# A change to a kernel

A Trainium2 kernel in Tile. Each change is traced through the code before it is run; then its result is given, and at the end why.

## The inputs

From the reference program:

~~~python
D_MODEL = 1024
BATCH = 1
SEQ = 512
DEPTH = 2
CTX_LEN = 256
GRID_W = 64
HEAD_DIM = 64
ROPE_THETA = 10000.0
QBLK = 128
EPS = 1e-6
A_HEADS = (D_MODEL // 2) // HEAD_DIM
A_KV_HEADS = A_HEADS // 4
A_WIDTH = A_HEADS * HEAD_DIM
B_WIDTH = D_MODEL - A_WIDTH
CONV_WIDTH = 31
AB_IN = A_WIDTH + 2 * A_KV_HEADS * HEAD_DIM + 2 * B_WIDTH
C_HEADS = (D_MODEL // 2) // HEAD_DIM
C_KV_HEADS = C_HEADS // 4
C_WIDTH = C_HEADS * HEAD_DIM
WINDOW = 128
D_WIDTH = D_MODEL - C_WIDTH
POOL_SIZES = (2, 4, 8, 16)
POOL_GROUP_WIDTH = D_WIDTH // len(POOL_SIZES)
CD_IN = C_WIDTH + 2 * C_KV_HEADS * HEAD_DIM + D_WIDTH
N_EXPERT_GROUPS = 4
EXPERTS_PER_GROUP = 8
N_EXPERTS = N_EXPERT_GROUPS * EXPERTS_PER_GROUP
TOP_K_INNER = 2
D_EXPERT = D_MODEL // 2
MOE_BLOCK = 128
kernel_name = 'hybrid_dit_gqa_conformer_swa_pool_hmoe'
~~~

The reference program's inputs, by name, type and shape:

~~~text
x: float32 [1, 512, 1024]
c: float32 [1, 1024]
ctx: float32 [1, 256, 1024]
c_ctx: float32 [1024]
mod_w: float32 [2, 1024, 6144]
mod_b: float32 [2, 6144]
ln1_g: float32 [2, 1024]
ln2_g: float32 [2, 1024]
w_in_ab: float32 [1, 1024, 1792]
w_out_ab: float32 [1, 1024, 1024]
q_norm_a: float32 [1, 64]
k_norm_a: float32 [1, 64]
conv_w: float32 [1, 31, 512]
conv_b: float32 [1, 512]
conv_ln_g: float32 [1, 512]
conv_ln_b: float32 [1, 512]
w_in_cd: float32 [1, 1024, 1280]
w_out_cd: float32 [1, 1024, 1024]
q_norm_c: float32 [1, 64]
k_norm_c: float32 [1, 64]
sink_c: float32 [1, 8]
pool_w: float32 [1, 4, 128, 128]
pool_scale: float32 [1, 512]
rt_grp_w: float32 [2, 1024, 4]
rt_grp_b: float32 [2, 4]
rt_exp_w: float32 [2, 1024, 32]
rt_exp_b: float32 [2, 32]
ex_gate: float32 [2, 32, 1024, 512]
ex_up: float32 [2, 32, 1024, 512]
ex_down: float32 [2, 32, 512, 1024]
~~~

## The kernel

This version passes the check below. Parts that the changes do not touch are left out, as marked.

~~~python
from contextlib import ExitStack
import concourse.bass as bass
import concourse.tile as tile
from concourse import mybir
from concourse._compat import with_exitstack
F32 = mybir.dt.float32
F32R = mybir.dt.float32r
BF = mybir.dt.bfloat16
I32 = mybir.dt.int32
AF = mybir.ActivationFunctionType
OP = mybir.AluOpType
AX = mybir.AxisListType
# ... lines 13 to 16 left out
D = 1024
KT = D // 128
NX, NC = 512, 256
XT, CT = NX // 128, NC // 128
NTK = NX + NC
TT = XT + CT
EPS = 1e-6
NE, NG, EPG, FE = 32, 4, 8, 512
# ... lines 25 to 34 left out
PAGE = 1024
# ... lines 36 to 49 left out
def hybrid_dit_kernel(ctx: ExitStack, tc: tile.TileContext, a, out, dbg=None):
# ... lines 51 to 55 left out
    keep = ctx.enter_context(tc.tile_pool(name="keep", bufs=1))
# ... lines 57 to 65 left out
    class Pages:
# ... lines 67 to 70 left out
        def drop(self, pool):
            assert not any(p[0] is pool for _, p in self.held.values())
            self.free = [p for p in self.free if p[0] is not pool]
        def new(self, name, dt=F32, shape=(128, PAGE), pools=None):
            fit = [i for i, p in enumerate(self.free) if pools is None or p[0] in pools]
            i = next((i for i in fit if self.free[i][0] is self.first), fit[0])
            pool, tag = place = self.free.pop(i)
            t = pool.tile(list(shape), dt, tag=tag, name=name, bufs=1)
            self.held[id(t)] = (t, place)
            return t
        def done(self, tiles):
            for t in tiles:
                self.free.append(self.held.pop(id(t))[1])
    pages = Pages()
    pages.add(keep, "R", 16)
    def load(src, n=4, pools=None, queue=nc.sync):
        w = [pages.new("w", pools=pools) for _ in range(n)]
        for i in range(n):
            queue.dma_start(w[i], src[i])
# ... lines 90 to 93 left out
    def x_tiles(*ts):
        if 0 in ts:
            xa = keep.tile([128, XT, D], F32, tag="X0", name="X0", bufs=1)
            Xs.update((t, xa[:, t, :]) for t in range(XT))
        for t in range(XT, TT):
            if t in ts:
                Xs[t] = keep.tile([128, D], F32, tag=f"X{t}", name=f"X{t}", bufs=1)
# ... lines 101 to 106 left out
    identb = keep.tile([128, 128], BF, name="identb")
    trib = keep.tile([128, 128], BF, name="trib")
    onesb = keep.tile([128, 128], BF, name="onesb")
    maskb = keep.tile([128, 2, 128], BF, name="maskb")
# ... lines 111 to 128 left out
    def gemv(l, ch, w):
# ... lines 130 to 135 left out
        pages.done(w)
# ... lines 137 to 151 left out
    rowD = [{n: dram.tile([2, D], F32, name=f"row{n}{l}") for n in ("g1", "A2", "B2", "g2")} for l in range(2)]
# ... lines 153 to 168 left out
    def row_bcast(l, name, r, dst):
        nc.sync.dma_start(dst, rowD[l][name][r:r + 1, :].to_broadcast([128, D]))
# ... lines 171 to 180 left out
    def rstd_of(work, src, junk):
        return rpow(work, square_sum(work, src, junk), 1, 1.0 / D)
    class Split:
# ... lines 184 to 189 left out
        def high(self, t):
            hi = pages.new("wh", F32R)
            nc.scalar.activation(hi, t, AF.Copy)
            self.parts[0].append(hi)
        def low(self, t, eng=nc.vector):
            lo = pages.new("wl", F32R)
            eng.tensor_tensor(lo, t, self.parts[0][len(self.parts[1])].bitcast(F32), OP.subtract)
            self.parts[1].append(lo)
            pages.done([t])
        def __call__(self, p, k, o, n):
            per = PAGE // self.width
            o += k % per * self.width
            return self.parts[p][k // per][:, o:o + n]
        def done(self):
            for p in self.parts:
                pages.done(p)
# ... lines 206 to 222 left out
    def qk_norm(l, t, ps, withq, v, work, room=None, fill=lambda n: None):
# ... lines 224 to 226 left out
        if room is None:
# ... lines 228 to 231 left out
        else:
            qn, W = room[0][:, 0:640], (room[1], room[2], room[2][:, 0:512])
# ... lines 234 to 271 left out
    def qk_trans(t, parts, QS, KS):
        qs, ks = parts
        pq = []
        if qs is not None:
# ... lines 276 to 284 left out
    class Attention:
        def __init__(self, l, work, units, QS, KS, v, oT, extra, between=lambda i: None):
# ... lines 287 to 322 left out
        def out(self, j, t):
            if t // 2 not in self.oT:
                self.oT[t // 2] = pages.new("oT", shape=(128, 2, 4, 128))
# ... lines 326 to 394 left out
    hD = [dram.tile([NTK, D], F32, name=f"hD{l}") for l in range(2)]
    xD = dram.tile([NTK * 2, 512], F32, name="xD")
    A2s = [None, None]
    class OutProj:
        def __init__(self, l, work, tiles, wo, feat, pre_a, pre_b, after_products, router, more):
# ... lines 400 to 403 left out
            for r in range(1 - l, -1, -1):
                for name in ("g1", "A2", "B2")[:3 - 2 * l]:
                    b = self.b[name, r] = pages.new(name) if r else work.tile([128, D], F32, name=f"{name}b")
# ... lines 407 to 409 left out
            for i in range(nt):
# ... lines 411 to 413 left out
                if p is not None:
# ... lines 415 to 422 left out
                if p is not None:
# ... lines 424 to 428 left out
                if p is not None:
# ... lines 430 to 432 left out
                    if p == TT - 1:
                        pages.done(b for (n, r), b in self.b.items() if r)
# ... lines 435 to 440 left out
                pages.done([self.f[s][1]])
            q, p = tiles[-2:]
            self.chain_a(p, S[p])
            router.ranks(q)
            self.chain_b(p, S[p])
            router.places(q)
            self.rows_a(p, S[p], nc.vector)
            self.rows_b(p, S[p])
            self.chain_c(p, S[p])
            router.select(p)
            router.ranks(p)
            router.places(p)
            router.finish()
        def parts(self, t):
            fh = self.work.tile([128, KT, 128], F32R, tag="fh", name="fh", bufs=2)
            fl = pages.new("fl", F32R, (128, KT, 128))
            self.f[t] = fh, fl
            o = 0
            for src in self.feat(t):
                n = src.shape[1]
                nc.scalar.activation(fh[:, o:o + n, :], src, AF.Copy)
                nc.vector.tensor_tensor(fl[:, o:o + n, :], src, fh[:, o:o + n, :].bitcast(F32), OP.subtract)
                o += n
        def mm(self, t, s, k0, k1):
            f = self.f[t]
            for k in range(k0, k1):
                for c, (x, p) in enumerate(((0, 0), (0, 1), (1, 0))):
                    for h in range(2):
                        nc.tensor.matmul(s["ps"][:, h * 512:(h + 1) * 512], f[x][:, k, :], self.wo[h](p, k, 0, 512),
                                         start=(k == 0 and c == 0), stop=(k == KT - 1 and c == 2))
        def chain_a(self, t, s):
            work, r = self.work, 0 if t < XT else 1
            tmp = s["tmp"] = work.tile([128, D], F32, tag="otmp", name="otmp", bufs=1)
            for h in range(2):
                c = slice(h * 512, (h + 1) * 512)
                nc.vector.tensor_tensor(tmp[:, c], s["ps"][:, c], self.b["g1", r][:, c], OP.mult)
                nc.vector.tensor_tensor(X(t)[:, c], X(t)[:, c], tmp[:, c], OP.add)
        def chain_b(self, t, s):
            r = 0 if t < XT else 1
            hT = s["hT"] = self.work.tile([128, KT, 128], F32, tag="h2T", name="h2T", bufs=1)
            for h in range(2):
                tp = sm("h2p")
                for i in range(4):
                    k = h * 4 + i
                    nc.tensor.transpose(tp[:, i * 128:(i + 1) * 128], X(t)[:, k * 128:(k + 1) * 128], ident)
                for i in range(4):
                    k = h * 4 + i
                    src, g = tp[:, i * 128:(i + 1) * 128], A2s[self.l][:, k, r:r + 1]
                    if h:
                        nc.vector.tensor_scalar(hT[:, k, :], src, g, None, op0=OP.mult)
                    else:
                        nc.scalar.activation(hT[:, k, :], src, AF.Copy, scale=g)
            s["rs"] = rstd_of(self.work, X(t), s["tmp"])
        def chain_c(self, t, s):
            lg = sm("lg")
            for k in range(KT):
                nc.tensor.matmul(lg[:, 0:36], s["hT"][:, k, :], rw[self.l][:, k, :], start=(k == 0), stop=(k == KT - 1))
# ... lines 498 to 504 stand in the diff
            x2 = s["x2"]
            if self.l == 0:
                nc.scalar.dma_start(xD[2 * t * 128:2 * (t + 1) * 128, :].rearrange("(p c) n -> p (c n)", c=2), X(t))
                nc.vector.scalar_tensor_tensor(x2, x2, s["rs"][:, 0:1], self.b["B2", 0 if t < XT else 1], OP.mult, OP.add)
            else:
                nc.scalar.activation(x2, X(t), AF.Copy, scale=s["rs"][:, 0:1])
            nc.scalar.dma_start(hD[self.l][tok(t), :], x2)
    def modulate_T(l, r, h, ps, dst):
        for i in range(4):
            k = h * 4 + i
            src = ps[:, i * 128:(i + 1) * 128]
            g, b = A2s[l][:, k, r:r + 1], modT[:, l, 24 + k, r:r + 1]
            if i % 2:
                nc.vector.tensor_scalar(dst[:, k, :], src, g, b, op0=OP.mult, op1=OP.add)
            else:
                nc.scalar.activation(dst[:, k, :], src, AF.Identity, bias=b, scale=g)
    def proj(ps, h, tk, w, o, n, ks=range(KT)):
        for k in ks:
            for c, (x, p) in enumerate(((0, 0), (0, 1), (1, 0))):
                nc.tensor.matmul(ps[:, o:o + n], h(x, k, tk), w(p, k, 0, n), start=(k == 0 and c == 0),
                                 stop=(k == KT - 1 and c == 2))
    nc.vector.memset(silu_c, 0.0)
    nc.sync.dma_start(cc, a["cc"].rearrange("p (k r) -> p k r", r=2))
    nc.sync.dma_start(mbT, a["mod_bT"].rearrange("p (l j) -> p l j", l=2))
    nc.sync.dma_start(lnT, a["lnT"].rearrange("p (i l k) -> p i l k", i=2, l=2))
    nc.scalar.activation(silu_c[:, :, 0:2], cc, AF.Silu)
    nc.gpsimd.memset(mhalf, -0.5)
    nc.gpsimd.memset(zeros, 0.0)
    nc.vector.memset(onesb, 1.0)
    rw = {}
    def router(l):
        rw[l] = keep.tile([128, KT, 36], F32, tag="rw", name="rw", bufs=1)
        nc.sync.dma_start(rw[l], a["rt_w"][:, l * KT * 36:(l + 1) * KT * 36].rearrange("p (k n) -> p k n", k=KT))
    def small_params():
        nc.sync.dma_start(convp, a["conv_p"].rearrange("p (c n) -> p c n", c=4))
        nc.sync.dma_start(gains, a["qk_g"].rearrange("(o l) n -> o l n", o=1).to_broadcast([128, 4, 64]))
        nc.sync.dma_start(rbias, a["rt_b"].rearrange("(o l) n -> o l n", o=1).to_broadcast([2, 2, 36]))
        router(0)
        nc.sync.dma_start(sinks, a["sink"].to_broadcast([128, 8]))
        nc.sync.dma_start(plsc, a["pool_s"])
    def small_tables(tri):
        nc.vector.tensor_copy(identb, ident)
        nc.vector.tensor_copy(trib, tri[:, 0:128])
        nc.vector.tensor_copy(maskb[:, 0, :], tri[:, 128:256])
        nc.vector.tensor_copy(maskb[:, 1, :], tri[:, 256:384])
        nc.vector.tensor_scalar(gains[:, 0::2, :], gains[:, 0::2, :], 0.125, None, op0=OP.mult)
    def col0(t):
        return t * 128 if t < XT else NX + SEP + (t - XT) * 128
    class Conv:
        def __init__(self, work, glu, acc):
            self.work, self.glu, self.acc = work, glu, acc
            self.v, self.p, self.part, self.started = [], [], {}, set()
        def add(self, ct):
            acc, glu, w = self.acc[:, ct, :], self.glu, lambda i: convp[:, ct, i:i + 1]
            def first():
# ... lines 560 to 588 left out
    def products_done(wo, feats, then):
        for k in range(4):
            for w in wo:
                pages.done([part[k] for part in w.parts])
        pages.done(feats)
        then()
    def mixer_ab(more, after_products):
        with pool_of("m0") as m0:
            pages.add(m0, "M", 4)
            acc = m0.tile([128, 4 * CW], F32, name="acc")
            xn = [pages.new("xn") for _ in range(3)] + [acc[:, i * D:(i + 1) * D] for i in range(3)]
# ... lines 600 to 621 left out
            with pool_of("m0r", "right") as mr, pool_of("m0h") as mh:
                hi = mh.tile([128, KT, NTK], F32R, name="hi")
# ... lines 624 to 626 left out
                with pool_of("m0a") as work:
                    last_q, KS = mixer_ab_in(work, xn, hi, v, glu, conv)
                with pool_of("m0b") as work:
# ... lines 630 to 634 left out
                    wo = mixer_ab_att(work, lambda t: hi[:, :, tok(t)], KS, v, oT, conv, last_q, last)
            slot = more()
            with pool_of("m0c") as work:
                def feat(t):
                    return oT[t // 2][:, t % 2], acc[:, :, col0(t):col0(t) + 128]
                OutProj(0, work, tiles, wo, feat, lambda t: ln_a(t, work, "yn", 1), ln_b,
                        lambda: products_done(wo, oT.values(), after_products), slot.router(work), lambda: slot.ahead(spare=2))
# ... lines 642 to 645 left out
    def mixer_ab_in(work, xn, hi, v, glu, conv):
# ... lines 647 to 649 left out
        def h(x, k, tk):
            return lows[k][:, tk] if x else hi[:, k, tk]
# ... lines 652 to 678 left out
        def conv_k(k):
            p = tps[k]
            hf = work.tile([128, NTK], F32, tag="W", name="hf", bufs=2)
            if k == 7:
                pages.done(xn[0:3])
                lows.append(pages.new("l7", F32R, (128, NTK)))
            for r, (o, n) in enumerate(((0, NX), (NX, NC))):
                nc.scalar.activation(hf[:, o:o + n], p[r][:, 0:n], AF.Identity, bias=modT[:, 0, k, r:r + 1], scale=A[:, k, r:r + 1])
            nc.vector.tensor_copy(hi[:, k, :], hf)
            eng = nc.gpsimd if k % 2 else nc.vector
            eng.tensor_tensor(lows[k], hf, hi[:, k, :].bitcast(F32), OP.subtract)
# ... lines 690 to 733 left out
        for ct in range(1, 4):
# ... lines 735 to 741 left out
            if ct == 2:
                w0.done()
# ... lines 744 to 758 left out
        w1.done()
# ... lines 760 to 764 left out
        for i in range(TT):
# ... lines 766 to 777 left out
            if i == TT - 1:
                wq.done()
                wkv.done()
                pages.done(lows[7:])
# ... lines 782 to 784 left out
            room = rooms[i] = [pages.new("room") for _ in range(3)] if i > 3 else None
            Q[i] = qk_norm(0, seq[i], P[i], True, v, work, room, lambda n: conv.fill(n))
            if i > 1:
                qk_trans(seq[i - 2], Q[i - 2], lambda t: hi[:, :, tok(t)], la)
# ... lines 789 to 795 left out
        def last(i):
            qk_trans(seq[i], Q[i], lambda t: hi[:, :, tok(t)], la)
            pages.done(rooms[i])
        return [lambda i=i: last(i) for i in (4, 5)], la
    mods = []
    def mixer_ab_att(work, QS, KS, v, oT, conv, last_q, last):
# ... lines 802 to 814 left out
        def extra(i):
# ... lines 816 to 823 left out
            if i % 2 == 0 and n < len(jobs):
# ... lines 825 to 831 left out
                if n >= len(jobs) - 2:
                    hh = n - len(jobs) + 2
                    wo[hh] = Split(raw[hh], 512)
                    st.extend((wo[hh], t) for t in raw[hh])
# ... lines 836 to 866 left out
    class Router:
        def __init__(self, l, nt, pool):
            self.l, self.nt = l, nt
            self.LG = pool.tile([128, nt, 36], F32, name="LG")
            self.O = pool.tile([128, 2 * nt, NE], BF, name="O")
            self.sums = pool.tile([128, NE], BF, name="sums")
# ... lines 873 to 875 left out
            self.cnt = pool.tile([128, NE], F32, name="cnt")
# ... lines 877 to 879 left out
        def select(self, t):
# ... lines 881 to 896 left out
            rhs = self.rhs = self.work.tile([128, 2, 3, NE], BF, tag="r_rhs", name="rhs", bufs=1)
# ... lines 898 to 902 left out
        def ranks(self, t):
            O2 = self.O[:, 2 * t:2 * t + 2, :]
            pr = sm("pr")[:, :2 * NE].rearrange("p (s e) -> p s e", e=NE)
            nc.tensor.matmul(pr, trib, O2, start=True, stop=False)
            if self.begun:
                nc.tensor.matmul(pr, onesb, self.sums[:, None, :].to_broadcast([128, 2, NE]), start=False, stop=False)
            nc.tensor.matmul(pr[:, 1, :], onesb, O2[:, 0, :], start=False, stop=True)
            rk = self.temp(2 * NE, "rk").rearrange("p (s e) -> p s e", e=NE)
            nc.vector.tensor_tensor(rk, pr, O2, OP.mult)
            rank = self.rank[:, 2 * t:2 * t + 2]
            nc.vector.tensor_reduce(rank, rk, AX.X, OP.add)
            self.eq = self.work.tile([128, 2, 256], BF, tag="r_eq", name="eq", bufs=1)
            for k in range(2):
                nc.vector.tensor_scalar(self.eq[:, k, :], C("iota"), rank[:, k:k + 1], None, op0=OP.is_equal)
            if self.begun:
                nc.gpsimd.tensor_tensor(self.sums, self.sums, O2[:, 0, :], OP.add)
                nc.gpsimd.tensor_tensor(self.sums, self.sums, O2[:, 1, :], OP.add)
            else:
                nc.gpsimd.tensor_tensor(self.sums, O2[:, 0, :], O2[:, 1, :], OP.add)
        def places(self, t):
            pg = sm("pg")[:, :6 * NE]
            for b in range(2):
                for k in range(2):
                    nc.tensor.matmul(pg[:, b * 96:(b + 1) * 96], self.eq[:, k, b * 128:(b + 1) * 128],
                                     self.rhs[:, k].rearrange("p c e -> p (c e)"), start=(k == 0), stop=(k == 1))
            val = self.val.rearrange("p b c e -> p (b c e)")
            if self.begun:
                nc.vector.tensor_tensor(val, val, pg, OP.add)
            else:
                nc.vector.tensor_copy(val, pg)
            self.begun = True
        def finish(self):
            val, T = self.val, self.temp
            tk = T(2 * NE, "tk").rearrange("p (b e) -> p b e", b=2)
            nc.vector.scalar_tensor_tensor(tk, val[:, :, 1, :], 128.0, val[:, :, 0, :], OP.mult, OP.add)
            for q in range(2):
                src = tk[q * 64:(q + 1) * 64].rearrange("p b (g q i) -> p b g q i", g=2, q=2)[:, :, :, q, :]
                nc.vector.tensor_scalar(gidx[q * 64:(q + 1) * 64].rearrange("p b (g i) -> p b g i", g=2), src,
                                        8192.0, None, op0=OP.add)
            pc = sm("pc")
            nc.tensor.matmul(pc[:, :NE], onesb, self.sums, start=True, stop=True)
            nc.vector.tensor_copy(self.cnt, pc[:, :NE])
            cv = self.cnt.rearrange("p (g q i) -> p g q i", g=2, q=2)
            nc.vector.tensor_tensor(cntp.rearrange("p (g i) -> p g i", g=2), cv[:, :, 0, :], cv[:, :, 1, :], OP.max)
            nc.vector.tensor_copy(cnti, self.cnt)
            if self.l == 0:
                nc.vector.tensor_scalar(sidx, tk, 2.0, C("half16k"), op0=OP.mult, op1=OP.add)
        def weights(self, work):
            nt, gl = self.nt, self.LG[:, :, 0:4]
            T = lambda shape, name: work.tile([128] + shape, F32, name=name)
            gm, gd, gs, d, ex = T([nt], "wgm"), T([nt, 4], "wgd"), T([nt], "wgs"), T([nt], "wd"), T([nt], "wex")
            nc.vector.tensor_reduce(gm, gl, AX.X, OP.max)
            nc.vector.tensor_tensor(gd, gl, gm[:, :, None].to_broadcast([128, nt, 4]), OP.subtract)
            nc.vector.tensor_tensor(d, self.m[:, 1, :], self.m[:, 0, :], OP.subtract)
            nc.scalar.activation(gd, gd, AF.Exp)
            nc.scalar.activation(ex, d, AF.Exp)
            nc.vector.tensor_reduce(gs, gd, AX.X, OP.add)
# ... lines 960 to 966 stand in the diff
                it = work.tile([128, nt * 128], I32, tag="ys", name="iotai", bufs=1)
                nc.gpsimd.iota(it, pattern=[[1, nt * 128]], base=0, channel_multiplier=0)
                nc.gpsimd.tensor_copy(self.iota, it)
                self.tokp = pool.tile([128, 2, NE // 2], F32, name="tokp")
                nc.vector.tensor_copy(self.tokp, gidx)
            self.tok = pool.tile([128, 2, NE], F32, name="tok")
            nc.vector.scalar_tensor_tensor(self.tok, val[:, :, 1, :], 128.0, val[:, :, 0, :], OP.mult, OP.add)
            nc.vector.tensor_scalar(self.tok, self.tok, 8192.0, None, op0=OP.add)
            wp = work.tile([128, 2 * nt, 3], BF, name="wparts")
            left, w = work.tile([128, 2 * nt], F32, name="wleft"), wt[:, :nt, :].rearrange("p t k -> p (t k)")
            for i in range(3):
                nc.vector.tensor_copy(wp[:, :, i], w)
# ... lines 979 to 990 stand in the diff
                                     ow[:, i].rearrange("p c e -> p (c e)"), start=(i == 0), stop=(i == 2 * nt - 1))
            self.ws = pool.tile([128, 2, NE], F32, name="ws")
            for b in range(2):
                nc.vector.tensor_copy(self.ws[:, b, :], ps[b][:, :NE])
                for i in (1, 2):
                    nc.vector.tensor_tensor(self.ws[:, b, :], self.ws[:, b, :], ps[b][:, i * NE:(i + 1) * NE], OP.add)
            if self.l == 0:
                self.wc = self.split(pool, self.ws, self.tok, "wc")
        def split(self, pool, w, tok, name):
            c = pool.tile(list(w.shape), F32, name=name)
            nc.vector.scalar_tensor_tensor(c, tok, float(NX), w, OP.is_ge, OP.mult)
            nc.vector.tensor_tensor(w, w, c, OP.subtract)
            return c
    order = [g * EPG + i for i in range(EPG) for g in range(NG)]
    def when(count, engines, body):
        c = nc.values_load(count, engines=engines, min_val=0, max_val=2 * NTK,
                           skip_runtime_bounds_check_because="a count of at most two assignments a token")
        with tc.If(c > BLK):
            body()
    def moe(run):
        l, nt = run.l, run.nt
        with pool_of(f"moe{l}") as pool:
            pages.add(pool, "S", NS[l])
            run.pools.append(pool)
            r = run.route
            run.ahead(FIRST[1])
            run.buffers(pool)
            dump(f"LG{l}", r.LG.rearrange("p t n -> p (t n)"))
            dump(f"cnt{l}", cnti)
            with pool_of(f"moew{l}") as run.wp:
                run.main()
            pages.drop(pool)
    TAIL = NE - 3
    class Experts:
        def __init__(self, l, nt, pools):
            self.l, self.nt, self.ntok, self.g2b, self.pools = l, nt, nt * 128, [], pools
            self.W, self.stores, self.hl = {}, [], {}
            self.queue = [(0, 0), (0, 1)]
            for n in range(1, NE):
                chunks = [(n, 0), (n, 1), (n - 1, 2)]
                self.queue += chunks[2:] + chunks[:2] if n == NE - 1 else chunks
            self.queue = [(n, i, p) for n, i in self.queue + [(NE - 1, 2)] for p in range(4)]
        def router(self, work):
            self.route.work = work
            return self.route
        def ahead(self, most=None, spare=0, queue=nc.sync):
            while self.queue and most != 0 and len(pages.free) > spare and any(p[0] in self.pools for p in pages.free):
                n, i, p = self.queue.pop(0)
                t = pages.new("w", pools=self.pools)
                self.W.setdefault((n, i), []).append(t)
                queue.dma_start(t, a["ex"][self.l, order[n], i, p])
                most = most and most - 1
        def used(self, *chunks):
            for c in chunks:
                pages.done(self.W.pop(c))
            self.ahead()
        def buffers(self, pool):
# ... lines 1048 to 1050 left out
            self.Xg = [[pool.tile([128, D], F32, name=f"Xg{b}{i}") for i in range(n)] for b, n in ((0, 3), (1, 1))]
            for t in self.Xg[0] + self.Xg[1]:
                nc.scalar.activation(t, zeros.to_broadcast([128, D]), AF.Copy)
            for ps in (self.gu, self.yy):
                nc.scalar.activation(ps.rearrange("p b n -> p (b n)"), zeros.to_broadcast([128, D]), AF.Copy)
# ... lines 1056 to 1059 left out
        def scatter(self, n, b):
            e, r = order[n], self.route
# ... lines 1062 to 1069 left out
        def times_gate(self, b, w, wc, place=None):
            place = b if place is None else place
            ys = self.wp.tile([128, 512], F32, tag=f"ys{place}", name="ys", bufs=(3, 1)[place])
            nc.scalar.activation(ys, self.g2b[0][:, 0:512], AF.Copy, scale=w)
            nc.vector.scalar_tensor_tensor(ys, self.g2b[0][:, 512:D], wc, ys, OP.mult, OP.add)
# ... lines 1075 to 1086 left out
        def result(self, n, yy):
            e, rows = order[n], slice(n % 2 * 64, (n % 2 + 1) * 64)
            ys = self.wp.tile([128, D], F32, tag="ys", name="ys", bufs=1)
            for c in range(2):
                self.scaled(ys[rows, c * 512:(c + 1) * 512], yy, self.route.ws[:, 0, e:e + 1], c)
            return ys
        def parts(self, n, ys):
            if n == NE - 2:
                self.hl[n // 2] = [pages.new(nm, F32R) for nm in ("hi", "lo")]
            elif n % 2 == 0:
                self.hl[n // 2] = [self.wp.tile([128, D], F32R, tag=nm, name=nm, bufs=1) for nm in ("hi", "lo")]
            hi, lo = self.hl[n // 2]
            rows, eng = slice(n % 2 * 64, (n % 2 + 1) * 64), nc.vector if n >= TAIL else nc.gpsimd
            for c in (slice(0, 512), slice(512, D)) if n >= TAIL else (slice(0, D),):
                nc.scalar.activation(hi[rows, c], ys[rows, c], AF.Copy)
                eng.tensor_tensor(lo[rows, c], ys[rows, c], hi[rows, c].bitcast(F32), OP.subtract)
        def onehot(self, tk):
            oh = self.wp.tile([128, self.ntok], F32R, tag="oh", name="oh", bufs=1)
            nc.vector.tensor_scalar(oh, self.route.iota, tk, None, op0=OP.is_equal)
            return oh
        def pair_onehot(self, m):
            c = (m % 2) * 8 + m // 2
            return self.onehot(self.route.tokp[:, 0, c:c + 1])
        def combine(self, m, oh, then=None):
            for c in range(2):
                for t in range(self.nt):
# ... lines 1113 to 1115 left out
                    if then and t % 3 == 1:
                        x, y = X(t)[:, c * 512:(c + 1) * 512], self.wp.tile([128, D], F32, tag="ys", name="ys", bufs=1)[:, 0:512]
# ... lines 1118 to 1123 left out
        def block(self, b, w, tk):
            hi, lo = (self.wp.tile([128, 512], F32R, tag=nm, name=nm, bufs=1) for nm in ("bhi", "blo"))
            ys = self.wp.tile([128, D], F32, tag="ys", name="ys", bufs=1)[:, 0:512]
# ... lines 1127 to 1129 left out
            nc.scalar.activation(hi, ys, AF.Copy)
            nc.gpsimd.tensor_tensor(lo, ys, hi.bitcast(F32), OP.subtract)
            for t in range(self.nt):
                for c in range(2):
                    rows = slice(c * 64, (c + 1) * 64)
                    ps = sm("cmb")
                    for i, y in enumerate((hi, lo)):
                        nc.tensor.matmul(ps, oh[rows, tok(t)], y[rows], start=(i == 0), stop=(i == 1))
                    self.add(t, c, ps)
        def transposed(self, src, b, n):
            xt = self.wp.tile([128, KT, 128], F32, tag=f"xt{b}", name=f"xt{b}", bufs=n)
# ... lines 1141 to 1159 left out
        def hidden(self, nb, tag="hh"):
            sg = self.wp.tile([128, 2, 256], F32, tag="sg", name="sg", bufs=1)
            hh = self.wp.tile([128, 2, 256], F32, tag=tag, name="hh", bufs=1)
            nc.scalar.activation(sg[:, :nb], self.gu[:, :nb, 0:256], AF.Silu)
            nc.vector.tensor_tensor(hh[:, :nb], sg[:, :nb], self.gu[:, :nb, 256:512], OP.mult)
            return hh
        def hidden_T(self, n, hh, nb):
            ps = sm("htp")
            for b in range(nb):
                for c in range(2):
                    nc.tensor.transpose(ps[:, (2 * b + c) * 128:(2 * b + c + 1) * 128], hh[:, b, c * 128:(c + 1) * 128], ident)
            if self.l == 1 and n > TAIL:
                t = pages.new("ht")[:, 0:512].rearrange("p (b c g n) -> p b c g n", b=2, c=2, g=2)
            else:
                t = self.wp.tile([128, 2, 2, 2, 64], F32, tag="ht", name="ht", bufs=1 + self.l)
            nc.vector.tensor_copy(t[:, :nb].rearrange("p b c g n -> p (b c g n)"), ps[:, :nb * 256])
            return t
        def mm_down(self, yy, b, t, w):
            for f in range(4):
                for c in range(2):
                    nc.tensor.matmul(yy[c * 64:(c + 1) * 64], t[:, b, f % 2, f // 2, :],
                                     w[f][:, c * 512:(c + 1) * 512], start=(f == 0), stop=(f == 3))
        def main(self):
            W, Xg = self.W, self.Xg
            xT, hT, oh = {}, {}, {}
            NP = NE // 2
            def pair_col(t, m):
                c = (m % 2) * 8 + m // 2
                return t[:, c:c + 1]
            def gather0(m):
                self.gather(Xg[0][m % 3], pair_col(gidx[:, 0], m))
            def gather1(m):
                c = (m % 2) * 8 + m // 2
                when(cntp[0:1, c:c + 1], [POOL], lambda: self.gather(Xg[1][0], pair_col(gidx[:, 1], m)))
            def trans(m, b):
                xT[m, b] = self.transposed(Xg[b][m % 3 if b == 0 else 0], b, 2 - b)
            def down(n, then=lambda: None):
                t, e = hT[n], order[n]
                yy = self.yy[:, 0, :] if self.l == 0 or n < TAIL else sm("yy")
                self.mm_down(yy, 0, t, W[n, 2])
                then()
                if self.l == 0:
                    when(cnti[0:1, e:e + 1], [PE], lambda: self.mm_down(self.yy[:, 1, :], 1, t, W[n, 2]))
                    self.used((n, 2))
                    self.scatter(n, 0)()
                    when(cnti[0:1, e:e + 1], [POOL], self.scatter(n, 1))
                    return
                m = n // 2 - (n < TAIL)
                if n and (n % 2 == 0 and n < TAIL or n in (TAIL, NE - 1)):
                    oh[m] = self.pair_onehot(m)
                if n == NE - 2:
                    self.combine(m - 1, oh.pop(m - 1))
                ys = self.result(n, yy)
                if m in oh and n < TAIL:
                    self.combine(m, oh.pop(m))
                self.parts(n, ys)
                if n < TAIL:
                    when(cnti[0:1, e:e + 1], COMPUTE, lambda: second(n))
                    self.used((n, 2))
            def second(n):
                e, r = order[n], self.route
                self.mm_down(self.yy[:, 1, :], 1, hT[n], W[n, 2])
                self.block(1, r.ws[:, 1, e:e + 1], r.tok[:, 1, e:e + 1])
            def rest():
                self.rest(self.wp, over, self.route.O, self.route.rank, self.nt)
            def second_rest():
                for n in range(TAIL, NE):
                    second(n)
                rest()
            gather0(0)
# ... lines 1230 to 1239 stand in the diff
            for n in range(NE):
                m, e = n // 2, order[n]
                w = W[n, 0] + W[n, 1]
                if n == NE - 1:
                    down(n - 1)
                    if self.l == 0:
                        rest()
                self.mm_gate_up(0, xT[m, 0], n % 2, w)
                when(cnti[0:1, e:e + 1], [PE], lambda: self.mm_gate_up(1, xT[m, 1], n % 2, w))
                self.used((n, 0), (n, 1))
# ... lines 1250 to 1255 stand in the diff
                    if m + 3 < NP:
                        gather0(m + 3)
                    if m + 2 < NP:
                        gather1(m + 2)
                def turn():
                    hT[n] = self.hidden_T(n, hh, 2)
                if 0 < n < NE - 1:
                    down(n - 1, turn if self.l else lambda: None)
                if n == 0 or n == NE - 1 or self.l == 0:
                    turn()
            if self.l == 1:
                when(self.tail[0:1], COMPUTE + SP_ONLY, second_rest)
            down(NE - 1)
            if self.l == 0:
                pages.done(self.g2b)
                next_weights(1, 2)
                return
            def store(t, c):
                c = slice(c * 512, (c + 1) * 512)
                nc.sync.dma_start(out[t * 128:(t + 1) * 128, c], X(t)[:, c])
            self.combine(NP - 1, oh.pop(NP - 1), store)
        def gates(self):
            t = pages.new("g2b", pools=[keep])
            self.g2b = [t]
            if self.l == 1:
                row_bcast(1, "g2", 0, t)
                return
            for r in range(2):
                for c in range(2):
                    src = rowD[0]["g2"][r:r + 1, c * 512:(c + 1) * 512]
                    nc.sync.dma_start(t[c * 64:(c + 1) * 64, r * 512:(r + 1) * 512], src.to_broadcast([64, 512]))
        def overflow(self, rp, cnt):
            nlev = (self.ntok - 2 * BLK) // BLK
            over = rp.tile([128, NE, nlev], F32, name="over")
            nc.vector.tensor_tensor(over, cnt[:, :, None].to_broadcast([128, NE, nlev]),
                                    C("lev")[:, None, :nlev].to_broadcast([128, NE, nlev]), OP.is_gt)
            self.nblk = rp.tile([128, NE], F32, name="nblk")
            nc.vector.tensor_reduce(self.nblk, over, AX.X, OP.add)
            tot = rp.tile([128, 1], F32, name="tot")
            nc.vector.tensor_reduce(tot, self.nblk, AX.X, OP.add)
            toti = rp.tile([128, 1], I32, name="toti")
            nc.vector.tensor_copy(toti, tot)
            if self.l == 1:
                self.tail = rp.tile([128, 1], I32, name="tail")
                nc.vector.tensor_scalar(tot, tot, float(2 * BLK), None, op0=OP.mult)
                for n in range(TAIL, NE):
                    nc.vector.tensor_tensor(tot, tot, cnt[:, order[n]:order[n] + 1], OP.max)
                nc.vector.tensor_copy(self.tail, tot)
            return toti
        def rest(self, rp, toti, O, rank, nt):
            l, ns, nblk, Xr = self.l, 2 * nt, self.nblk, self.Xg[0][0]
            W = [pages.new("w") for _ in range(12)]
            nrest = nc.values_load(toti[0:1, 0:1], min_val=0, max_val=MAXOVF,
                                   skip_runtime_bounds_check_because="24 blocks of 64 hold all the assignments")
            with tc.If(nrest > 0):
# ... lines 1311 to 1321 left out
                cmp = rp.tile([128, MAXOVF, NE], BF, name="cmp", **spare)
# ... lines 1323 to 1331 left out
                slot = rp.tile([128, ns], F32, name="slot")
# ... lines 1333 to 1349 left out
                with tc.For_i(0, nrest, 1) as i:
# ... lines 1351 to 1371 left out
                    t = self.hidden_T(0, self.hidden(1, ("hhr", "hh")[l]), 1)
# ... lines 1373 to 1375 left out
                    else:
                        wc = self.route.split(rp, rf[:, 2:3], rf[:, 1:2], "wcr")
# ... lines 1378 to 1380 left out
            pages.done(W)
    PAD = 8
    def mixer_cd(more, after_products):
        with pool_of("m1") as m1:
            Qs = {}
            def QS(t):
                if t not in Qs:
                    Qs[t] = pages.new("QS1", F32R, (128, 8, 128), [keep, m1])
# ... lines 1389 to 1409 left out
    def mixer_cd_in(m1, mk, work, QS, KS, v, us):
# ... lines 1411 to 1419 left out
        def rows(t):
            y = Y[t] = [pages.new("y", pools=[keep, m1] if t in seq[:2] else None) for _ in range(2)]
            ss = square_sum(mk, X(t), y[1])
            def normed():
                rs = rpow(mk, ss, 1, 1.0 / D)
# ... lines 1425 to 1428 left out
        def trans(t):
# ... lines 1430 to 1439 left out
            hi = pages.new("hi", F32R, (128, KT, 128), pools)
            pages.done(y[0:1])
            lo = pages.new("lo", F32R, (128, KT, 128), pools)
            for g in range(2):
# ... lines 1444 to 1451 left out
                nc.vector.tensor_copy(hi[:, ks, :], hf[:, ks, :])
                nc.vector.tensor_tensor(lo[:, ks, :], hf[:, ks, :], hi[:, ks, :].bitcast(F32), OP.subtract)
            pages.done(y[1:2])
            Y[t] = hi, lo
# ... lines 1456 to 1481 left out
        pages.first = work
# ... lines 1483 to 1490 left out
        for i, t in enumerate(seq):
# ... lines 1492 to 1506 left out
            pages.done(Y.pop(t))
# ... lines 1508 to 1517 left out
        for w in (wkv, wq, wu):
            w.done()
# ... lines 1520 to 1545 left out
    def mixer_cd_att(work, QS, KS, v, us, oT, uT, last):
# ... lines 1547 to 1557 left out
        def extra(i):
# ... lines 1559 to 1567 left out
            if i % 4 == 3:
                pages.done([QS(i // 4)])
            if 0 <= n < len(jobs):
# ... lines 1571 to 1579 left out
                if n >= len(jobs) - 2:
                    hh = n - len(jobs) + 2
                    wo[hh] = Split(raw[hh], 512)
                    st.extend((wo[hh], t) for t in raw[hh])
# ... lines 1584 to 1587 left out
        def pool(g):
            mean = pool_sum(work, g, us, POOLS[g])
            def mix(q):
                py = sm("py")
                nc.tensor.matmul(py, pw[:, g, :], q, start=True, stop=True)
                if g % 2 == 0:
                    uT.append(pages.new("uT", shape=(128, 2, NX)))
# ... lines 1595 to 1613 left out
    def extra_slot(l):
        gp = right[0].enter_context(pool_of(f"route{l}", "right"))
        p = right[1].enter_context(pool_of(f"x4{l}", "right"))
        pages.add(p, "T", NT[l])
        nt = TT if l == 0 else XT
        run = Experts(l, nt, [keep, p])
        run.route = Router(l, nt, gp)
        run.ahead(spare=(5, 2)[l])
# ... lines 1622 to 1626 left out
    def before_experts():
        run = runs[-1]
        run.ahead(G1)
        run.gates()
        run.ahead(FIRST[0])
    def close_slot():
        for t in list(pages.held.values()):
            if t[1][0] is runs[-1].pools[1]:
                pages.done([t[0]])
# ... lines 1636 to 1644 left out
def constants():
# ... lines 1646 to 1670 left out
    for w in POOLS:
        lo = np.clip(t - w // 2, 0, NX)
        hi = np.clip(t - w // 2 + w, 0, NX)
        v = (f(1.0) / (hi - lo).astype(f))
# ... lines 1675 to 1677 left out
def layouts(i):
    import numpy as np
    i = {k: np.asarray(v) for k, v in i.items()}
    def rows(w, n=D):
        s = w.shape
        return np.swapaxes(w.reshape(*s[:-2], s[-2] // 128, 128, s[-1]), -3, -2)
    def paged(w):
        s = w.shape[:w.ndim - 2]
        s = s[:s.index(128)] if 128 in s else s
        return np.swapaxes(w.reshape(*s, 128, -1, PAGE), -3, -2)
# ... lines 1688 to 1703 left out
    ug = np.stack([u.reshape(D, 4, 128), g.reshape(D, 4, 128)], 2).reshape(D, 2, 512)
    w4 = np.zeros((4, 4, 128, PAGE), wa.dtype)
# ... lines 1706 to 1709 left out
    w3 = np.zeros((3, 4, 128, PAGE), wc.dtype)
# ... lines 1711 to 1715 left out
    att = wo[:, :512].reshape(2, 2, 4, 64, D).transpose(0, 2, 1, 3, 4).reshape(2, 512, D)
# ... lines 1717 to 1733 left out
    ex = ex.reshape(2, NE, 3, 4, 128, PAGE)
# ... lines 1735 to 1737 left out
def kernel(**inputs):
# ... lines 1739 to 1748 left out
    out = nc.dram_tensor("out_0_dram", (NX, D), _mybir.dt.float32, kind="ExternalOutput").ap()
# ... lines 1750 to 1752 left out
    return r.results[0]["out_0_dram"].reshape(1, NX, D)
~~~

## The check

Each version is built for the chip and then run in the instruction-level simulator with its race detector on. The run must end, and the outputs must be finite and agree with the reference within bounds. A version can fail by a data race, a semaphore race, a deadlock, NaN or inf, wrong values, a read of memory that it has not written, or a refusal by the build. The simulator fills memory that was never written with NaN and refuses most reads of bytes that still belong to an earlier tile. Tile gives a tile its slot at its first write; tiles of one tag take their slots in the order in which the code first writes them, while other ready work may be reordered; a deadlock over slots is found when the kernel is built.

## Change 1, to the kernel above

~~~diff
--- before.py
+++ after.py
@@ -498,7 +498,7 @@
             nc.vector.scalar_tensor_tensor(self.router.LG[:, t, :], lg[:, 0:36], s["rs"][:, 0:1],
                                            lbias[:, 0 if t < XT else 1, :], OP.mult, OP.add)
         def rows_a(self, t, s, eng):
-            s["x2"] = self.work.tile([128, D], F32, tag="x2", name="x2", bufs=1)
+            s["x2"] = self.work.tile([128, D], F32, tag="x2", name="x2", bufs=1) if eng is nc.gpsimd else s["tmp"]
             if self.l == 0:
                 eng.tensor_tensor(s["x2"], X(t), self.b["A2", 0 if t < XT else 1], OP.mult)
         def rows_b(self, t, s):
@@ -960,7 +960,7 @@
             nc.vector.scalar_tensor_tensor(d, ex, 1.0, gs, OP.add, OP.mult)
             nc.vector.reciprocal(wt[:, :nt, 0], d)
             nc.vector.tensor_tensor(wt[:, :nt, 1], wt[:, :nt, 0], ex, OP.mult)
-        def slots(self, pool, work):
+        def slots(self, pool, work, room):
             nt, val = self.nt, self.val
             if self.l == 1:
                 self.iota = pool.tile([128, nt * 128], F32, name="iotaf")
@@ -979,12 +979,12 @@
                 if i < 2:
                     nc.vector.tensor_tensor(left, w, wp[:, :, i], OP.subtract)
                     w = left
-            ow = work.tile([128, 2 * nt, 3, NE], BF, tag=("xt1", "hi")[self.l], name="ow", bufs=1)
+            ow = room[:, 512:512 + nt * 6 * NE].rearrange("p (s c e) -> p s c e", c=3, e=NE)
             nc.vector.tensor_tensor(ow, self.O[:, :, None, :].to_broadcast([128, 2 * nt, 3, NE]),
                                     wp[:, :, :, None].to_broadcast([128, 2 * nt, 3, NE]), OP.mult)
             ps = [sm("wps")[:, :3 * NE] for _ in range(2)]
             for i in range(2 * nt):
-                eq = work.tile([128, 256], BF, name="eqf", bufs=1, tag=("sg", "hh")[i % 2])
+                eq = room[:, i % 2 * 256:i % 2 * 256 + 256]
                 nc.vector.tensor_scalar(eq, C("iota"), self.rank[:, i:i + 1], None, op0=OP.is_equal)
                 for b in range(2):
                     nc.tensor.matmul(ps[b], eq[:, b * 128:(b + 1) * 128],
@@ -1230,10 +1230,8 @@
             gather1(0)
             gather0(1)
             gather0(2)
-            self.ahead(queue=nc.gpsimd)
-            self.route.weights(self.wp)
-            over = self.overflow(self.pool, self.route.cnt)
-            self.route.slots(self.pool, self.wp)
+            room = pages.new("slots", BF, (128, 2 * PAGE))
+            self.ahead()
             trans(0, 0)
             trans(0, 1)
             gather1(1)
@@ -1250,6 +1248,11 @@
                 if n == NE - 1 and self.l == 0:
                     next_weights(0, 2)
                 hh = self.hidden(2)
+                if n == 0:
+                    self.route.weights(self.wp)
+                    over = self.overflow(self.pool, self.route.cnt)
+                    self.route.slots(self.pool, self.wp, room)
+                    pages.done([room])
                 if n % 2 and m + 1 < NP:
                     trans(m + 1, 0)
                     trans(m + 1, 1)
~~~

### Trace

1. The diff, hunk by hunk.
 - `rows_a`: `s["x2"]` is the "x2" tile only when `eng is nc.gpsimd`; otherwise it is `s["tmp"]`, tag "otmp", [128, 1024] F32, bufs=1.
 - `slots` gains the parameter `room`.
 - `ow` moves from tag "xt1"/"hi" to `room[:, 512:512 + nt*6*NE]`; `eq` moves from tags "sg"/"hh" to `room[:, 0:256]` and `room[:, 256:512]`.
 - `main`, before the loop: a BF page `room` is taken, `ahead` goes to the sync queue, and `weights`, `overflow` and `slots` leave this place.
 - `main`, trip n=0: those three calls run after `self.hidden(2)`, then `pages.done([room])`.

2. `rows_a` in the tail. The order is `chain_a(p)`, `chain_b(p)`, `router.places(q)`, `rows_a(p, S[p], nc.vector)`, `rows_b`. Does anything still need `tmp` when it becomes x2? `chain_a` writes the product into it and adds it to X. `chain_b` ends with `rstd_of(self.work, X(t), s["tmp"])`, where it is only the junk output. `rs` is a separate result. So nothing printed reads the old contents after `rows_a`. At l=0 `eng.tensor_tensor(s["x2"], X(t), b["A2"])` overwrites all 1024 columns, then `scalar_tensor_tensor(x2, x2, rs, B2)` updates in place and the scalar DMA stores it. The shape is that of the old x2.

3. At l=1 `rows_a` writes nothing, and `rows_b` writes x2 in full with `nc.scalar.activation(x2, X(t), AF.Copy, scale=rs)`. This write on ScalarE follows the junk pass into the same tile, and the scale reads `rs`, which follows the junk pass. It is the same tile object, so its access history carries the WAW edge. No unwritten column reaches `hD`.

4. Can the "otmp" slot jam? The next "otmp" tile would wait for the DMA out of `tmp`. In the tail p is the last tile, and no later `chain_a` is printed. Inside the loop the engine passed to `rows_a` stands in left-out lines. A `nc.gpsimd` call keeps the old tile. A vector call placed before `chain_b` would be harmed by the junk write, but no printed line shows one. The place closes on the printed tail only.

5. `room` in bytes. `(128, 2 * PAGE)` BF is 2048 × 2 = 4096 bytes a partition; a normal page is 1024 × 4 = 4096. They are equal, so the page tag does not grow. `ow` at nt=6: 6·6·32 = 1152 elements, columns 512 to 1663. At nt=4: 768, columns 512 to 1279. Both stay under 2048. The view (s c e) with c=3, e=32 gives s = 1152/96 = 12 = 2·nt, and 768/96 = 8 = 2·nt. The two eq halves, 0–255 and 256–511, do not meet `ow`.

6. The eq trips. i=0 writes columns 0–255 and two matmuls read its 128-column halves. i=1 uses 256–511. i=2 writes 0–255 again after the i=0 matmuls: a WAR between VectorE and TensorE inside one tile. The separate tiles used to give this through slot release; now it comes from the tile access history, which tracks RAW, WAR and WAW. The last trip, i=11 (or 7), uses 256–511. Each matmul reads `ow[:, i]`, 96 contiguous columns written before the loop. Both operands are bf16 in SBUF and both outputs are PSUM tiles as before.

7. Is a page free when `room` is taken? `fit[0]` would fail on an empty list. "R" holds 16, `gates` takes one, and "S" adds NS[l] just before `run.ahead(FIRST[1])`, whose limit can leave pages over. NS and FIRST are left out. The old call at this very point drained whatever was free with no limit and is useful only if pages remained; no printed line shows exhaustion.

8. Does one page less starve the weights? `self.queue` runs (0,0),(0,1),(1,0),(1,1),(0,2). At n=0 eight pages are needed. `used((0,0),(0,1))` returns eight and calls `ahead`. By `down(0)` in n=1, (1,0),(1,1),(0,2) must have been loaded: with the first eight freed, (1,0),(1,1),(0,2) are 12 pages even if all are live at once. "R" alone less g2b and `room` gives 14, with the T and S pages on top. At n=1 `room` is back in `free` before the next `used`. Middle and end trips hold the same page count as before. `pages.drop(pool)` finds `room` already returned.

9. Does the page tag form a cycle? `room` is first written by VectorE at n=0, on a page whose earlier occupant was already done. The next occupant is a weight load issued by a later `ahead`, so it waits for the wps matmuls of n=0. Those depend on router results and on weights loaded earlier on the sync queue, never on that load. `self.ahead()` on sync loads into pages whose users came earlier in the code. No cycle appears.

10. Moved names. Who reads `ws`, `wc`, `tok`, `tokp`, `iota`, `over`, `nblk` or `tail` first? The n=0 lines before the move are `mm_gate_up`, `used` and `hidden`; from the printed lines these take xT, w and `gu`. `down(0)`, with `scatter` or `result`, comes at n=1. `second` and `pair_onehot` come later still. `rest` reads `over` through a closure of `main`, assigned at n=0. `wt` is written in `weights` before `slots` copies it. The bodies of `transposed`, `gather`, `mm_gate_up` are left out, but their printed arguments name none of these.

11. Inputs of the moved calls: LG, O, rank, val, cnt and m live with the router. `gidx` is only read by the gathers, so `tokp` gets the same values. `ranks` and `places` of this layer have ended, and the next layer's Router is built later. Nothing printed overwrites them during n=0.

12. Tags and PSUM. `hidden` at n=0 now writes "sg" and "hh" first, without the eqf tiles in between. `turn()` reads `hh` after `slots`; `slots` no longer allocates that tag, so `hh` stays live safely. This would have been a trap had eq kept "hh". `iotai` takes "ys" before `result` does at n=1, and its copy to `iota` ends it. The two "wps" tiles are allocated together, after the transposes and before `sm("htp")`; no other sm tile is held across them. `gu` is already accumulated, and wps are other tiles; the Trainium skill's PSUM page makes the hazard bank and quadrant sharing, which two live tiles never do under Tile.

13. Weighing. The riskiest new access is the eq half rewritten in `room` while older matmuls may still read it; access tracking of the one tile closes it. The remaining uncertainty is the free-page count with unseen constants, and the unseen `rows_a` calls. No fault follows from the printed lines, so a pass is expected.

Verdict before the run: it passes the check (chance of passing: 85 in 100).

### Result

The version passed the check.

## Why change 1 passed

A near version deadlocked:

~~~text
DeadlockException: Deadlock detected!
Tile ow_4489 (needed by I-4490, InstTensorTensor from kernel.py::983) is waiting for a slot of tag 'xt1' of pool 'moew0' (bufs=1); all of that tag's slots are held by xt1_4385.
Tile w_4598 (needed by I-4599, InstDMACopy from kernel.py::1041) is waiting for a slot of tag 'R3' of pool 'keep' (bufs=1); all of that tag's slots are held by w_4171.
If the tiles on a line above must be live at the same time, raise bufs= for their tag or give some of them another tag.
  line 1751, in kernel: with _tile.TileContext(nc) as tc:
~~~

From that version to this one:

~~~diff
--- before.py
+++ after.py
@@ -961,5 +961,5 @@
             nc.vector.reciprocal(wt[:, :nt, 0], d)
             nc.vector.tensor_tensor(wt[:, :nt, 1], wt[:, :nt, 0], ex, OP.mult)
-        def slots(self, pool, work):
+        def slots(self, pool, work, room):
             nt, val = self.nt, self.val
             if self.l == 1:
@@ -980,10 +980,10 @@
                     nc.vector.tensor_tensor(left, w, wp[:, :, i], OP.subtract)
                     w = left
-            ow = work.tile([128, 2 * nt, 3, NE], BF, tag=("xt1", "hi")[self.l], name="ow", bufs=1)
+            ow = room[:, 512:512 + nt * 6 * NE].rearrange("p (s c e) -> p s c e", c=3, e=NE)
             nc.vector.tensor_tensor(ow, self.O[:, :, None, :].to_broadcast([128, 2 * nt, 3, NE]),
                                     wp[:, :, :, None].to_broadcast([128, 2 * nt, 3, NE]), OP.mult)
             ps = [sm("wps")[:, :3 * NE] for _ in range(2)]
             for i in range(2 * nt):
-                eq = work.tile([128, 256], BF, name="eqf", bufs=1, tag=("sg", "hh")[i % 2])
+                eq = room[:, i % 2 * 256:i % 2 * 256 + 256]
                 nc.vector.tensor_scalar(eq, C("iota"), self.rank[:, i:i + 1], None, op0=OP.is_equal)
                 for b in range(2):
@@ -1231,4 +1231,5 @@
             gather0(1)
             gather0(2)
+            room = pages.new("slots", BF, (128, 2 * PAGE))
             self.ahead()
             trans(0, 0)
@@ -1245,11 +1246,12 @@
                 when(cnti[0:1, e:e + 1], [PE], lambda: self.mm_gate_up(1, xT[m, 1], n % 2, w))
                 self.used((n, 0), (n, 1))
+                if n == NE - 1 and self.l == 0:
+                    next_weights(0, 2)
+                hh = self.hidden(2)
                 if n == 0:
                     self.route.weights(self.wp)
                     over = self.overflow(self.pool, self.route.cnt)
-                    self.route.slots(self.pool, self.wp)
-                if n == NE - 1 and self.l == 0:
-                    next_weights(0, 2)
-                hh = self.hidden(2)
+                    self.route.slots(self.pool, self.wp, room)
+                    pages.done([room])
                 if n % 2 and m + 1 < NP:
                     trans(m + 1, 0)
~~~

The place most likely to break was `ow`. `trans(0, 1)` stores its result in tag "xt1", whose bufs is `2 - b` = 1. That tile, `xT[0, 1]`, is read in trip 0 and again in trip 1 by `mm_gate_up(1, xT[m, 1], n % 2, w)`, since m = 0 in both. Once `slots` stands inside trip 0, an `ow` under the same tag needs a slot whose last reader comes later in the code.

The near version did this at layer 0. Its message says ow_4489 waits for 'xt1' of 'moew0', held by xt1_4385. Its second line, w_4598 waiting for 'R3' held by w_4171, is likely a follow-on; the message does not link the two. The rule comes from the code and the message: a one-slot tag cannot be taken before its holder's last read.

Before the change, `slots` ran ahead of `trans(0, 1)`, so `ow` was finished first. Now `ow = room[:, 512:512 + nt * 6 * NE]` lies in a page taken by `pages.new("slots", BF, (128, 2 * PAGE))`, returned only after `slots`. The `eq` halves moved too; after `hidden(2)` a tile of tag "hh" would have met the live `hh` that `turn()` still reads. No run of that variant is shown.

On a chip. No chip run of this version is shown, and a pass in the simulator leaves that open.

The trace in hindsight. Step 12 came nearest: it saw that an `eq` under "hh" would meet the live `hh`. Yet the trace never asked the same of "xt1", which step 1 names, although `xT[0, 1]` is read again in trip 1; step 13 instead ranked the `eq` rewrite highest. Step 5 recounts correctly: 1152 elements to column 1663, 768 to column 1279, 4096 bytes. Step 7 rested on left-out `NS` and `FIRST` and partly on a guess about the old call; step 4 lacked the loop's `rows_a` calls. The pass settles the doubts about free pages and slot cycles for this build.

To carry over. When a block that borrows a one-slot tag is moved past the first write of that tag's regular tile, find that tile's last reader, later loop trips included, and check that it comes before the borrowed tile's first write, or that the borrowed tile no longer needs the slot.
